# A change to a kernel

A Trainium2 kernel in Tile. Each change is traced through the code before it is run; then its result is given, and at the end why.

## The inputs

From the reference program:

~~~python
D_MODEL = 2048
BATCH = 1
SEQ = 512
DEPTH = 1
CHUNK = 64
Q_BLOCK = 128
SB_HEADS = 8
SB_HEAD_DIM = 128
SB_WIDTH = SB_HEADS * SB_HEAD_DIM
SGU_GROUPS = 8
SGU_GROUP_DIM = 128
SGU_WIDTH = SGU_GROUPS * SGU_GROUP_DIM
SGU_LEN = 128
D_FF = 4 * D_MODEL
IN_COLS = 3 * SB_WIDTH + 2 * SGU_WIDTH + 2 * D_MODEL
EPS = 1e-6
kernel_name = "hybrid_stickbreak_sgu_block"
_drawn_inputs = setup_inputs
def setup_inputs(seed: int = 0) -> dict:
    key = jax.random.key(seed)
    ks = jax.random.split(key, 16)
    f32 = jnp.float32
    nrm = lambda k, shape, s: jax.random.normal(k, shape, f32) * s
    return {
        "x": nrm(ks[0], (BATCH, SEQ, D_MODEL), 1.0),
        "g_mix": 1.0 + nrm(ks[1], (DEPTH, D_MODEL), 0.05),
        "w_in": nrm(ks[2], (DEPTH, D_MODEL, IN_COLS), D_MODEL ** -0.5),
        "g_q": 1.0 + nrm(ks[3], (DEPTH, SB_HEADS, SB_HEAD_DIM), 0.05),
        "g_k": 1.0 + nrm(ks[4], (DEPTH, SB_HEADS, SB_HEAD_DIM), 0.05),
        "sgu_ln_g": 1.0 + nrm(ks[5], (DEPTH, SGU_WIDTH), 0.05),
        "sgu_ln_b": nrm(ks[6], (DEPTH, SGU_WIDTH), 0.02),
        "w_spatial": nrm(ks[7], (DEPTH, SGU_GROUPS, SGU_LEN, SGU_LEN), SGU_LEN ** -0.5),
        "b_spatial": 1.0 + nrm(ks[8], (DEPTH, SGU_GROUPS, SGU_LEN), 0.05),
        "w_oa": nrm(ks[9], (DEPTH, SB_WIDTH, D_MODEL), SB_WIDTH ** -0.5),
        "w_ob": nrm(ks[10], (DEPTH, SGU_WIDTH, D_MODEL), SGU_WIDTH ** -0.5),
        "w_out": nrm(ks[11], (DEPTH, D_MODEL, D_MODEL), D_MODEL ** -0.5),
        "g_ff": 1.0 + nrm(ks[12], (DEPTH, D_MODEL), 0.05),
        "w_ff1": nrm(ks[13], (DEPTH, D_MODEL, D_FF), D_MODEL ** -0.5),
        "w_ff2": nrm(ks[14], (DEPTH, D_FF, D_MODEL), D_FF ** -0.5),
    }
def setup_inputs(seed=0):
    import zlib
    import numpy as np
    out = dict(_drawn_inputs(seed))
    spreads = {}
    factors = {'g_q': 7.947, 'g_k': 7.617, 'sgu_ln_g': 3.799, 'sgu_ln_b': 8.0, 'b_spatial': 3.626}
    for name, (base, spread) in spreads.items():
        noise = np.random.default_rng([zlib.crc32(name.encode()), seed]).standard_normal(out[name].shape)
        drawn = base * np.exp(spread * noise) if base else spread * noise
        out[name] = __import__('jax').numpy.asarray(drawn.astype(out[name].dtype))
    for name, factor in factors.items():
        out[name] = (out[name] * factor).astype(out[name].dtype)
    return out
~~~

## The kernel

This version passes the check below.

~~~python
import collections
from contextlib import ExitStack
import concourse.bass as bass
import concourse.tile as tile
from concourse import mybir
from concourse.masks import make_identity
from concourse._compat import with_exitstack
F32 = mybir.dt.float32
F32R = mybir.dt.float32r
AF = mybir.ActivationFunctionType
ALU = mybir.AluOpType
AX = mybir.AxisListType
P = 128
D = 2048
S = 512
NTB = S // P
KT = D // P
HEADS = 8
SBW = 1024
SGW = 1024
GROUPS = 8
DFF = 4 * D
EPS = 1e-6
CK = 2
W = 512
@with_exitstack
def tile_hybrid_layer(ctx: ExitStack, tc: tile.TileContext, x, g_mix, w_in, g_q, g_k, ln_g, ln_b,
                      w_sp, b_sp, w_oa, w_ob, w_out, g_ff, w_ff1, w_ff2, out):
    nc = tc.nc
    const = ctx.enter_context(tc.tile_pool(name="const", bufs=1))
    wpool = ctx.enter_context(tc.tile_pool(name="wpool", bufs=3))
    small = ctx.enter_context(tc.tile_pool(name="small", bufs=8))
    slots = ctx.enter_context(tc.tile_pool(name="slots", bufs=81))
    ps_acc = ctx.enter_context(tc.tile_pool(name="ps_acc", bufs=5, space=bass.MemoryType.PSUM))
    ps_aux = ctx.enter_context(tc.tile_pool(name="ps_aux", bufs=3, space=bass.MemoryType.PSUM))
    def slot(name, dt=F32):
        return slots.tile([P, 512], dt, name=name, tag="slot")
    def acc(name):
        return ps_acc.tile([P, 512], F32, name=name, tag="acc")
    def aux(name):
        return ps_aux.tile([P, 512], F32, name=name, tag="aux")
    def tiny(n, name):
        return small.tile([P, n], F32, name=name, tag=f"tiny{n}")
    def f32(ap):
        return ap.bitcast(F32)
    def mm3(o, lh, rh, start, stop, **kw):
        nc.tensor.matmul(o, lhsT=lh[0], rhs=rh[0], start=start, stop=False, **kw)
        nc.tensor.matmul(o, lhsT=lh[0], rhs=rh[1], start=False, stop=False, **kw)
        nc.tensor.matmul(o, lhsT=lh[1], rhs=rh[0], start=False, stop=stop, **kw)
    state = {"load": None}
    behind = collections.deque()
    def step():
        if behind:
            behind.popleft()()
    def flush():
        while behind:
            step()
    def weight(wap, kt, c0, w=W):
        ck = CK * W // w
        raw = wpool.tile([P, ck, w], F32, name="w_raw", tag="w_raw", bufs=3)
        state["load"] = nc.sync.dma_start(
            out=raw, in_=wap[kt * P:(kt + ck) * P, c0:c0 + w].rearrange("(k p) c -> p k c", p=P))
        hi = wpool.tile([P, ck, w], F32R, name="w_hi", tag="w_piece", bufs=6)
        nc.scalar.copy(out=hi, in_=raw)
        lo = wpool.tile([P, ck, w], F32R, name="w_lo", tag="w_piece", bufs=6)
        nc.vector.tensor_tensor(out=lo, in0=raw, in1=f32(hi), op=ALU.subtract)
        return hi, lo
    def split(src, name, scale=None):
        hi, lo = slot(name + "_hi", F32R), slot(name + "_lo", F32R)
        split_to(hi, lo, src, scale)
        return hi, lo
    def split_to(hi, lo, src, scale=None):
        if scale is None:
            nc.scalar.copy(out=hi, in_=src)
            nc.vector.tensor_tensor(out=lo, in0=src, in1=f32(hi), op=ALU.subtract)
        else:
            nc.scalar.activation(out=hi, in_=src, func=AF.Copy, scale=scale)
            nc.vector.scalar_tensor_tensor(out=lo, in0=src, scalar=scale, in1=f32(hi),
                                           op0=ALU.mult, op1=ALU.subtract)
    early = []
    def by_token(wap, c0, lhs, nk, evac, name):
        o = [acc(name) for _ in range(NTB)]
        for kt in range(0, nk, CK):
            hi, lo = early.pop() if early else weight(wap, kt, c0)
            for tb in range(NTB):
                for k in range(CK):
                    a = [part[:, tb * P:(tb + 1) * P] for part in lhs(kt + k)]
                    mm3(o[tb], a, (hi[:, k, :], lo[:, k, :]), kt + k == 0, kt + k == nk - 1)
            step()
        for tb in range(NTB):
            evac(tb, o[tb])
    def by_column(wap, c0, rhs, nk, evac, name, w=W):
        o = [acc(name) for _ in range(w // P)]
        ck = CK * W // w
        for kt in range(0, nk, ck):
            hi, lo = weight(wap, kt, c0, w)
            for c in range(w // P):
                for k in range(ck):
                    a = [part[:, k, c * P:(c + 1) * P] for part in (hi, lo)]
                    mm3(o[c], a, rhs(kt + k), kt + k == 0, kt + k == nk - 1)
            for _ in range(ck // CK):
                step()
        for c in range(w // P):
            evac(c, o[c])
    def strassen(wap, r0, c0, rhs, evac):
        KH = 4
        half = []
        for h in range(2):
            raw = wpool.tile([P, KH, 2, P], F32, name="w_raw", tag="w_raw", bufs=3)
            state["load"] = nc.sync.dma_start(
                out=raw.rearrange("p k h c -> p k (h c)"),
                in_=wap[r0:r0 + 2 * KH * P, c0:c0 + 2 * P].rearrange("(k h p) c -> h p k c", p=P, h=2)[h])
            half.append(raw)
        w11, w21 = half[0][:, :, 0, :], half[0][:, :, 1, :]
        w12, w22 = half[1][:, :, 0, :], half[1][:, :, 1, :]
        sums = [wpool.tile([P, 2, KH, P], F32, name="w_sum", tag="w_piece", bufs=6) for _ in range(2)]
        sa, sc, sd, sb = sums[0][:, 0], sums[0][:, 1], sums[1][:, 0], sums[1][:, 1]
        for o, a, b in ((sa, w11, w21), (sc, sa, w22), (sd, sc, w12), (sb, w21, w22)):
            nc.gpsimd.tensor_tensor(out=o, in0=a, in1=b, op=ALU.add)
        banks = [acc("q") for _ in range(4)]
        for w, name, b, first, last in ((w11, "y11", 0, True, False), (w12, "y21", 1, True, True),
                                        (sa, "m7", 2, True, False), (sc, "m6", 0, False, False),
                                        (sd, "y22", 3, True, True), (w22, "m4", 2, False, True),
                                        (sb, "m5", 0, False, True)):
            both = wpool.tile([P, 2, KH, P], F32R, name="w_both", tag="w_piece", bufs=6)
            split_to(both[:, 0], both[:, 1], w)
            o = banks[b][:, :2 * P]
            for k in range(KH):
                mm3(o, (both[:, 0, k, :], both[:, 1, k, :]), rhs(k, name), first and k == 0, k == KH - 1,
                    skip_group_check=True)
            evac(name, o)
    warm = const.tile([P, 1], F32, name="warm")
    nc.gpsimd.memset(warm, 0.0)
    nc.scalar.activation(out=warm, in_=warm, func=AF.Sigmoid)
    ident = const.tile([P, P], F32, name="ident")
    make_identity(nc, ident)
    ones = const.tile([P, P], F32, name="ones")
    nc.gpsimd.memset(ones, 1.0)
    past = const.tile([P, P], F32, name="past")
    nc.gpsimd.memset(past, 1.0)
    nc.gpsimd.affine_select(out=past, in_=past, compare_op=ALU.is_gt, fill=0.0, base=0,
                            pattern=[[-1, P]], channel_multiplier=1)
    later = const.tile([P, P], F32, name="later")
    nc.gpsimd.memset(later, 0.0)
    nc.gpsimd.affine_select(out=later, in_=later, compare_op=ALU.is_gt,
                            fill=1.0, base=0, pattern=[[-1, P]], channel_multiplier=1)
    mhalf = const.tile([P, 4], F32, name="mhalf")
    nc.gpsimd.memset(mhalf, -0.5)
    def rsqrt(ms, n, name):
        r = tiny(n, name)
        nc.gpsimd.tensor_tensor(out=r, in0=ms, in1=mhalf[:, :n], op=ALU.pow)
        return r
    gm = const.tile([16, P], F32, name="gm")
    nc.sync.dma_start(out=gm, in_=g_mix.rearrange("o (k p) -> (o k) p", p=P))
    gains = const.tile([32, P], F32, name="gains")
    gT = const.tile([P, 16], F32, name="gT")
    gT2 = const.tile([P, 32], F32, name="gT2")
    def turn_gains(src, dst):
        n = src.shape[0]
        gp = aux("gp")
        nc.tensor.transpose(out=gp[:, :n], in_=src, identity=ident[:n, :n])
        nc.vector.tensor_copy(out=dst, in_=gp[:, :n])
    def load_gains():
        nc.sync.dma_start(out=gains[0:16, :], in_=g_ff.rearrange("o (k p) -> (o k) p", p=P))
        nc.sync.dma_start(out=gains[16:24, :], in_=g_q[0])
        nc.sync.dma_start(out=gains[24:32, :], in_=g_k[0])
    ss = const.tile([P, NTB, 7], F32, name="ss")
    rstd = const.tile([P, NTB], F32, name="rstd")
    rstd_b = const.tile([P, S], F32, name="rstd_b")
    xq = {}
    hT = []
    def load_xk(kt):
        t = slot("xk")
        nc.sync.dma_start(out=t.rearrange("p (b c) -> p b c", b=NTB),
                          in_=x[:, kt * P:(kt + 1) * P].rearrange("(b p) c -> p b c", p=P))
        for tb in range(NTB):
            xq[tb, kt] = t[:, tb * P:(tb + 1) * P]
        xq[kt] = t
    def load_x(q):
        for tb in range(NTB):
            t = slot("xq")
            nc.sync.dma_start(out=t, in_=x[tb * P:(tb + 1) * P, q * 512:(q + 1) * 512])
            for c in range(4):
                xq[tb, 4 * q + c] = t[:, c * P:(c + 1) * P]
            xq["r", tb, q] = t
    def squares(q):
        if q == 0:
            for kt in range(4):
                sq = slot("sq")
                nc.scalar.activation(out=sq, in_=xq[kt], func=AF.Square)
                nc.vector.tensor_reduce(out=ss[:, :, kt:kt + 1], in_=sq.rearrange("p (b c) -> p b c", b=NTB),
                                        axis=AX.X, op=ALU.add)
        else:
            for tb in range(NTB):
                sq = slot("sq")
                nc.scalar.activation(out=sq, in_=xq["r", tb, q], func=AF.Square,
                                     accum_out=ss[:, tb, 3 + q:4 + q])
    def hT_of(k):
        if k == len(hT):
            t = aux("xT")
            for tb in range(NTB):
                nc.tensor.transpose(out=t[:, tb * P:(tb + 1) * P], in_=xq[tb, k], identity=ident)
            hT.append(split(t, "hT", gT[:, k:k + 1]))
        return hT[k]
    def scale_of_x():
        ms = tiny(4, "ms")
        nc.vector.tensor_reduce(out=ms, in_=ss, axis=AX.X, op=ALU.add)
        nc.vector.tensor_scalar(out=ms, in0=ms, scalar1=1.0 / D, scalar2=EPS, op0=ALU.mult, op1=ALU.add)
        nc.gpsimd.tensor_tensor(out=rstd, in0=ms, in1=mhalf, op=ALU.pow)
    def along(r, r_b):
        rp = aux("rp")
        for tb in range(NTB):
            dg = slot("dg")
            nc.vector.tensor_scalar(out=dg[:, :P], in0=ident, scalar1=r[:, tb:tb + 1], scalar2=None,
                                    op0=ALU.mult)
            nc.tensor.matmul(rp[:, tb * P:(tb + 1) * P], lhsT=ones, rhs=dg[:, :P], start=True, stop=True)
        nc.vector.tensor_copy(out=r_b, in_=rp)
    load_xk(0)
    turn_gains(gm, gT)
    load_xk(1)
    early.append(weight(w_in[0], 0, 0))
    load_xk(2)
    load_xk(3)
    behind.extend([lambda: load_x(1), lambda: load_x(2), lambda: (load_x(3), squares(0), load_gains()),
                   lambda: squares(1), lambda: squares(2), lambda: squares(3), scale_of_x,
                   lambda: turn_gains(gains, gT2),
                   lambda: along(rstd, rstd_b)])
    win = w_in[0]
    oT = [None] * HEADS
    scale = float(P) ** -0.5
    def heads_of(c0, g0, half, name):
        n, parts = [], []
        def evac(tb, o):
            raw = slot(name + "_raw")
            nc.scalar.activation(out=raw, in_=o, func=AF.Copy, scale=rstd[:, tb:tb + 1])
            sq = slot("sq")
            nc.gpsimd.tensor_tensor(out=sq, in0=raw, in1=raw, op=ALU.mult)
            m = tiny(4, "m")
            nc.vector.tensor_reduce(out=m, in_=sq.rearrange("p (h d) -> p h d", d=P), axis=AX.X,
                                    op=ALU.add)
            nc.vector.tensor_scalar(out=m, in0=m, scalar1=1.0 / P, scalar2=EPS, op0=ALU.mult,
                                    op1=ALU.add)
            r = rsqrt(m, 4, "r")
            raw3 = raw.rearrange("p (h d) -> p h d", d=P)
            nc.vector.tensor_tensor(out=raw3, in0=raw3, in1=r.unsqueeze(2).to_broadcast([P, 4, P]),
                                    op=ALU.mult)
            n.append(raw)
        by_token(win, c0 + half * W, hT_of, KT, evac, name)
        def head(h):
            t = aux(name + "T")
            for tb in range(NTB):
                nc.tensor.transpose(out=t[:, tb * P:(tb + 1) * P], in_=n[tb][:, h * P:(h + 1) * P],
                                    identity=ident)
            g = g0 + half * 4 + h
            parts.append(split(t, name + "T", gT2[:, g:g + 1]))
        behind.extend([lambda h=h: head(h) for h in range(4)])
        return parts
    def attention(half, qT, kT, v):
        a, aT = {}, {}
        def weights(h):
            room = {0: ("a", 384), 1: ("b", 0), 2: ("a", 0), 3: ("c", 0)}
            beta = {k: slot("beta") for k in "abc"}
            for tb in (3, 2, 1, 0):
                n = (tb + 1) * P
                key, c = room[tb]
                z = aux("z")
                mm3(z[:, :n], [q[:, tb * P:n] for q in qT[h]], [k[:, :n] for k in kT[h]], True, True)
                b = beta[key][:, c:c + n]
                keep = slot("keep")
                nc.scalar.activation(out=keep[:, :n], in_=z[:, :n], func=AF.Sigmoid, scale=-scale)
                nc.scalar.activation(out=b, in_=z[:, :n], func=AF.Sigmoid, scale=scale)
                nc.vector.tensor_tensor(out=keep[:, n - P:n], in0=keep[:, n - P:n], in1=later, op=ALU.max)
                rest = slot("rest")
                nc.vector.tensor_tensor_scan(out=rest[:, :n][:, ::-1], data0=keep[:, :n][:, ::-1],
                                             data1=keep[:, :n][:, ::-1], initial=1.0,
                                             op0=ALU.mult, op1=ALU.min)
                nc.gpsimd.tensor_tensor(out=b[:, n - P:], in0=b[:, n - P:], in1=past, op=ALU.mult)
                nc.vector.tensor_tensor(out=b[:, :n - 1], in0=b[:, :n - 1], in1=rest[:, 1:n], op=ALU.mult)
                a[h, tb] = b
        def turn(h):
            hi = {k: slot("aT_hi", F32R) for k in "abc"}
            lo = {k: slot("aT_lo", F32R) for k in "abc"}
            for sb in range(NTB):
                t = aux("aT")
                for tb in range(sb, NTB):
                    nc.tensor.transpose(out=t[:, tb * P:(tb + 1) * P],
                                        in_=a[h, tb][:, sb * P:(sb + 1) * P], identity=ident)
                key, c = {0: ("a", 0), 1: ("b", 0), 2: ("c", 0), 3: ("b", 384)}[sb]
                n = S - sb * P
                parts = hi[key][:, c:c + n], lo[key][:, c:c + n]
                split_to(*parts, t[:, sb * P:])
                aT[h, sb] = parts
        def product(h):
            o = aux("o")
            for sb in range(NTB):
                mm3(o[:, sb * P:], [p[:, h * P:(h + 1) * P] for p in v[sb]], aT[h, sb],
                    sb == 0, sb == NTB - 1)
            oT[half * 4 + h] = split(o, "oT")
        steps = [[(weights, 0)], [], [(weights, 1)], [(turn, 0)], [(weights, 2)], [(product, 0), (turn, 1)], [(weights, 3)], [(product, 1), (turn, 2)], [], [(product, 2), (turn, 3)], [], [(product, 3)]]
        return [lambda fs=fs: [f(h) for f, h in fs] for fs in steps]
    for half in range(2):
        qT = heads_of(0, 16, half, "q")
        kT = heads_of(SBW, 24, half, "k")
        v = []
        by_token(win, 2 * SBW + half * W, hT_of, KT,
                 lambda tb, o, v=v: v.append(split(o, "v", rstd[:, tb:tb + 1])), "v")
        behind.extend(attention(half, qT, kT, v))
    def gate(c0, name):
        g = []
        def evac(c, o):
            s = slot(name)
            nc.vector.tensor_tensor(out=s, in0=o, in1=rstd_b, op=ALU.mult)
            nc.scalar.activation(out=s, in_=s, func=AF.Sigmoid)
            g.append(s)
        by_column(win, c0, hT_of, KT, evac, name)
        return g
    GA = 3 * SBW + 2 * SGW
    merged_a = []
    ga = [gate(GA, "ga"), gate(GA + W, "ga")]
    flush()
    for j in range(D // W):
        g = ga[j] if j < 2 else gate(GA + j * W, "ga")
        def evac_a(c, o):
            m = slot("merged_a")
            nc.vector.tensor_tensor(out=m, in0=o, in1=g[c], op=ALU.mult)
            merged_a.append(m)
        by_column(w_oa[0], j * W, lambda k: oT[k], SBW // P, evac_a, "ya")
    vg = {}
    VS = 3 * SBW + SGW
    for half in range(2):
        def evac_v(tb, o):
            t = slot("vg")
            nc.scalar.activation(out=t, in_=o, func=AF.Gelu, scale=rstd[:, tb:tb + 1])
            vg[tb, half] = t
        by_token(win, VS + half * W, hT_of, KT, evac_v, "vg")
    ref = state["load"]
    lng, lnb = [], []
    with tc.issue_after(ref.ins):
        for half in range(2):
            for src, dst, nm in ((ln_g, lng, "lng"), (ln_b, lnb, "lnb")):
                t = slot(nm)
                nc.sync.dma_start(out=t, in_=src[:, half * W:(half + 1) * W].to_broadcast([P, W]))
                dst.append(t)
    vn = {}
    def normed(tb):
        st = tiny(12, "st")
        for half in range(2):
            nc.vector.bn_stats(out=st[:, half * 6:half * 6 + 6], in_=vg[tb, half])
        mv = tiny(2, "mv")
        nc.vector.bn_aggr(out=mv, in_=st)
        ve = tiny(1, "ve")
        nc.vector.tensor_scalar(out=ve, in0=mv[:, 1:2], scalar1=EPS, scalar2=None, op0=ALU.add)
        r = rsqrt(ve, 1, "r")
        for half in range(2):
            t = vg[tb, half]
            y = slot("y")
            nc.vector.tensor_scalar(out=y, in0=t, scalar1=mv[:, 0:1], scalar2=r, op0=ALU.subtract,
                                    op1=ALU.mult)
            nc.gpsimd.tensor_tensor(out=y, in0=y, in1=lng[half], op=ALU.mult)
            nc.gpsimd.tensor_tensor(out=y, in0=y, in1=lnb[half], op=ALU.add)
            vn[tb, half] = split(y, "vn")
    behind.extend([lambda tb=tb: normed(tb) for tb in range(NTB)])
    u = []
    for half in range(2):
        def evac_u(c, o):
            t = slot("u")
            nc.vector.tensor_tensor(out=t, in0=o, in1=rstd_b, op=ALU.mult)
            nc.scalar.activation(out=t, in_=t, func=AF.Gelu)
            u.append(t)
        by_column(win, 3 * SBW + half * W, hT_of, KT, evac_u, "u")
    wsT = []
    with tc.issue_after(ref.ins):
        ws, bs = [], []
        for half in range(2):
            t = slot("ws")
            nc.sync.dma_start(out=t.rearrange("p (g j) -> p g j", g=4),
                              in_=w_sp[0, half * 4:half * 4 + 4].rearrange("g i j -> i g j"))
            ws.append(t)
            t = slot("bs")
            nc.sync.dma_start(out=t, in_=b_sp.rearrange("o g i -> o (g i)")[:, half * W:(half + 1) * W]
                              .to_broadcast([P, W]))
            bs.append(t)
    def spatial(half):
        t = aux("wsT")
        for g in range(4):
            nc.tensor.transpose(out=t[:, g * P:(g + 1) * P], in_=ws[half][:, g * P:(g + 1) * P],
                                identity=ident)
        m = slot("wsm")
        nc.vector.tensor_copy(out=m[:64, :], in_=t[:64, :])
        m3 = m.rearrange("p (g i) -> p g i", g=4)
        nc.vector.memset(m3[64:, :, :64], 0.0)
        nc.vector.tensor_copy(out=m3[64:, :, 64:],
                              in_=t.rearrange("p (g i) -> p g i", g=4)[64:, :, 64:])
        for i in range(2):
            pair = slot("wsp", F32R)
            p3 = pair.rearrange("p (g h i) -> p g h i", g=2, h=2)
            split_to(p3[:, :, 0, :], p3[:, :, 1, :], m3[:, 2 * i:2 * i + 2, :])
            wsT.append(pair)
    sT = []
    def mixed(g):
        half, c = g // 4, (g % 4) * P
        both = wsT[g // 2][:, (g % 2) * 2 * P:(g % 2 + 1) * 2 * P]
        t = slot("smix")
        for pair in range(2):
            o = aux("mix").rearrange("p (b h i) -> p b h i", b=2, h=2)
            for b in range(2):
                vh, vl = (p[:, c:c + P] for p in vn[pair * 2 + b, half])
                nc.tensor.matmul(o[:, b].rearrange("p h i -> p (h i)"), lhsT=vh, rhs=both, start=True,
                                 stop=False)
                nc.tensor.matmul(o[:, b, 1], lhsT=vl, rhs=both[:, :P], start=False, stop=True)
            t3 = t[:, pair * 2 * P:(pair + 1) * 2 * P].rearrange("p (b i) -> p b i", b=2)
            nc.vector.tensor_tensor(out=t3, in0=o[:, :, 1, :], in1=bs[half][:, c:c + P].unsqueeze(1)
                                    .to_broadcast([P, 2, P]), op=ALU.add)
            nc.vector.tensor_tensor(out=t3, in0=o[:, :, 0, :], in1=t3, op=ALU.add)
        nc.gpsimd.tensor_tensor(out=t, in0=t, in1=u[g], op=ALU.mult)
        sT.append(split(t, "sT"))
    flush()
    behind.extend([lambda: spatial(0), lambda: spatial(1)])
    behind.extend([lambda g=g: mixed(g) for g in range(GROUPS)])
    gb = [gate(GA + D, "gb"), gate(GA + D + W, "gb")]
    mT = []
    for j in range(D // W):
        g = gb.pop(0) if gb else gate(GA + D + j * W, "gb")
        flush()
        def evac_b(c, o):
            m = slot("merged")
            nc.vector.tensor_tensor(out=m, in0=o, in1=g[c], op=ALU.mult)
            nc.gpsimd.tensor_tensor(out=m, in0=m, in1=merged_a[j * 4 + c], op=ALU.add)
            mT.append(split(m, "mT"))
        by_column(w_ob[0], j * W, lambda k: sT[k], SGW // P, evac_b, "yb")
    x2 = {}
    x2T = []
    h2T = []
    ss2 = const.tile([P, NTB, 4], F32, name="ss2")
    for j in range(D // W):
        def evac_x(tb, o):
            t = x2[tb, j]
            nc.vector.tensor_tensor(out=t, in0=o, in1=t, op=ALU.add)
            sq = slot("sq")
            nc.scalar.activation(out=sq, in_=t, func=AF.Square, accum_out=ss2[:, tb, j:j + 1])
        ref = state["load"]
        with tc.issue_after(ref.ins):
            for tb in range(NTB):
                t = slot("x2")
                nc.sync.dma_start(out=t, in_=x[tb * P:(tb + 1) * P, j * W:(j + 1) * W])
                x2[tb, j] = t
        by_token(w_out[0], j * W, lambda k: mT[k], KT, evac_x, "xo")
        def turned(c, j=j):
            t = aux("x2T")
            for tb in range(NTB):
                nc.tensor.transpose(out=t[:, tb * P:(tb + 1) * P], in_=x2[tb, j][:, c * P:(c + 1) * P],
                                    identity=ident)
            k = j * 4 + c
            keep = slot("x2T")
            nc.scalar.copy(out=keep, in_=t)
            x2T.append(keep)
            h2T.append(split(t, "h2T", gT2[:, k:k + 1]))
        behind.extend([lambda c=c, turned=turned: turned(c) for c in range(4)])
    ms2 = tiny(4, "ms2")
    nc.vector.tensor_reduce(out=ms2, in_=ss2, axis=AX.X, op=ALU.add)
    nc.vector.tensor_scalar(out=ms2, in0=ms2, scalar1=1.0 / D, scalar2=EPS, op0=ALU.mult, op1=ALU.add)
    rstd2 = rsqrt(ms2, 4, "rstd2")
    behind.append(lambda: along(rstd2, rstd_b))
    HS = S // 2
    PAIRS = 4
    chunks = DFF // (PAIRS * 2 * P)
    def hidden(f, p):
        act = []
        def evac_f(c, o):
            t = slot("relu")
            nc.vector.scalar_tensor_tensor(out=t, in0=o, scalar=0.0, in1=rstd_b, op0=ALU.max, op1=ALU.mult)
            nc.scalar.activation(out=t, in_=t, func=AF.Square)
            act.append(t)
        by_column(w_ff1[0], (f * PAIRS + p) * 2 * P, lambda k: h2T[k], KT, evac_f, "f1", w=2 * P)
        return act
    def factors(act):
        y11, y12, y21, y22 = act[0][:, :HS], act[0][:, HS:], act[1][:, :HS], act[1][:, HS:]
        ta, tb = slot("m"), slot("m")
        m7, m6, m4, m5 = ta[:, :HS], ta[:, HS:], tb[:, :HS], tb[:, HS:]
        nc.gpsimd.tensor_tensor(out=m7, in0=y12, in1=y22, op=ALU.subtract)
        nc.gpsimd.tensor_tensor(out=m6, in0=m7, in1=y11, op=ALU.subtract)
        nc.gpsimd.tensor_tensor(out=m4, in0=y21, in1=m6, op=ALU.add)
        nc.gpsimd.tensor_tensor(out=m5, in0=y11, in1=y12, op=ALU.subtract)
        y = {}
        for name, src in (("y11", y11), ("y21", y21), ("m7", m7), ("m6", m6), ("y22", y22),
                          ("m4", m4), ("m5", m5)):
            t = slot("ys", F32R)
            y[name] = (t[:, :HS], t[:, HS:])
            split_to(*y[name], src)
        return y
    early = hidden(0, 0)
    for f in range(chunks):
        ys = [factors(early)]
        ys += [factors(hidden(f, p)) for p in range(1, PAIRS)]
        if f < chunks - 1:
            early = hidden(f + 1, 0)
        for j in range(D // (2 * P)):
            ca, cb = x2T[2 * j], x2T[2 * j + 1]
            a11, a12, a21, a22 = ca[:, :HS], ca[:, HS:], cb[:, :HS], cb[:, HS:]
            takes = {"y11": [(a11, ALU.add)], "y21": [(a11, ALU.add)], "m7": [(a22, ALU.add)],
                     "m6": [(a21, ALU.subtract)], "y22": [(a12, ALU.add)], "m4": [(a21, ALU.add)],
                     "m5": [(a22, ALU.subtract), (a12, ALU.add)]}
            def evac_y(name, o):
                for a, op in takes[name]:
                    nc.vector.tensor_tensor(out=a, in0=a, in1=o, op=op)
            strassen(w_ff2[0], f * PAIRS * 2 * P, j * 2 * P, lambda k, name: ys[k][name], evac_y)
            if f == chunks - 1:
                for pb in range(2):
                    t = aux("xo")
                    for b in range(2):
                        for c in range(2):
                            tb = pb * 2 + b
                            nc.tensor.transpose(out=t[:, (b * 2 + c) * P:(b * 2 + c + 1) * P],
                                                in_=(ca, cb)[c][:, tb * P:(tb + 1) * P], identity=ident)
                    r = slot("out")
                    nc.scalar.copy(out=r, in_=t)
                    nc.sync.dma_start(
                        out=out[pb * 2 * P:(pb + 1) * 2 * P, j * 2 * P:(j + 1) * 2 * P]
                        .rearrange("(b p) c -> p b c", p=P),
                        in_=r.rearrange("p (b c) -> p b c", b=2))
_INS = ["x", "g_mix", "w_in", "g_q", "g_k", "sgu_ln_g", "sgu_ln_b", "w_spatial", "b_spatial",
        "w_oa", "w_ob", "w_out", "g_ff", "w_ff1", "w_ff2"]
def kernel(**inputs):
    import numpy as np
    import concourse.bacc as bacc
    from concourse.bass_utils import run_bass_kernel_spmd as run
    nc = bacc.Bacc("TRN2", target_bir_lowering=False, num_devices=1)
    arrays, args = {}, {}
    for name in _INS:
        a = np.ascontiguousarray(inputs[name])
        arrays[f"in_{name}_dram"] = a
        args[name] = nc.dram_tensor(f"in_{name}_dram", a.shape, mybir.dt.from_np(a.dtype),
                                    kind="ExternalInput").ap()
    out = nc.dram_tensor("out_0_dram", (S, D), F32, kind="ExternalOutput").ap()
    args["x"] = args["x"][0]
    with tile.TileContext(nc, schedule_with_timeline_sim=True) as tc:
        tile_hybrid_layer(tc, *[args[n] for n in _INS], out)
    r = run(nc, [arrays], core_ids=[0])
    return r.results[0]["out_0_dram"].reshape(1, S, D)
~~~

## The check

Each version is built for the chip and then run in the instruction-level simulator with its race detector on. The run must end, and the outputs must be finite and agree with the reference within bounds. A version can fail by a data race, a semaphore race, a deadlock, NaN or inf, wrong values, a read of memory that it has not written, or a refusal by the build. The simulator fills memory that was never written with NaN and refuses most reads of bytes that still belong to an earlier tile. Tile gives a tile its slot at its first write; tiles of one tag take their slots in the order in which the code first writes them, while other ready work may be reordered; a deadlock over slots is found when the kernel is built.

## Change 1, to the kernel above

~~~diff
--- before.py
+++ after.py
@@ -23,6 +23,8 @@
 EPS = 1e-6
 CK = 2
 W = 512
+RAWS = 8
+SLOTS = 72
 @with_exitstack
 def tile_hybrid_layer(ctx: ExitStack, tc: tile.TileContext, x, g_mix, w_in, g_q, g_k, ln_g, ln_b,
                       w_sp, b_sp, w_oa, w_ob, w_out, g_ff, w_ff1, w_ff2, out):
@@ -30,7 +32,7 @@
     const = ctx.enter_context(tc.tile_pool(name="const", bufs=1))
     wpool = ctx.enter_context(tc.tile_pool(name="wpool", bufs=3))
     small = ctx.enter_context(tc.tile_pool(name="small", bufs=8))
-    slots = ctx.enter_context(tc.tile_pool(name="slots", bufs=81))
+    slots = ctx.enter_context(tc.tile_pool(name="slots", bufs=SLOTS))
     ps_acc = ctx.enter_context(tc.tile_pool(name="ps_acc", bufs=5, space=bass.MemoryType.PSUM))
     ps_aux = ctx.enter_context(tc.tile_pool(name="ps_aux", bufs=3, space=bass.MemoryType.PSUM))
     def slot(name, dt=F32):
@@ -57,7 +59,7 @@
             step()
     def weight(wap, kt, c0, w=W):
         ck = CK * W // w
-        raw = wpool.tile([P, ck, w], F32, name="w_raw", tag="w_raw", bufs=3)
+        raw = wpool.tile([P, ck, w], F32, name="w_raw", tag="w_raw", bufs=RAWS)
         state["load"] = nc.sync.dma_start(
             out=raw, in_=wap[kt * P:(kt + ck) * P, c0:c0 + w].rearrange("(k p) c -> p k c", p=P))
         hi = wpool.tile([P, ck, w], F32R, name="w_hi", tag="w_piece", bufs=6)
@@ -102,33 +104,41 @@
                 step()
         for c in range(w // P):
             evac(c, o[c])
-    def strassen(wap, r0, c0, rhs, evac):
-        KH = 4
-        half = []
-        for h in range(2):
-            raw = wpool.tile([P, KH, 2, P], F32, name="w_raw", tag="w_raw", bufs=3)
+    def strassen(wap, r0, c0, lhs, evac):
+        KH = 2
+        def piece(name, dt=F32R, tag="w_piece", bufs=6):
+            return wpool.tile([P, KH, W], dt, name=name, tag=tag, bufs=bufs)
+        def quarter(h, c):
+            raw = piece("w_raw", F32, "w_raw", RAWS)
             state["load"] = nc.sync.dma_start(
-                out=raw.rearrange("p k h c -> p k (h c)"),
-                in_=wap[r0:r0 + 2 * KH * P, c0:c0 + 2 * P].rearrange("(k h p) c -> h p k c", p=P, h=2)[h])
-            half.append(raw)
-        w11, w21 = half[0][:, :, 0, :], half[0][:, :, 1, :]
-        w12, w22 = half[1][:, :, 0, :], half[1][:, :, 1, :]
-        sums = [wpool.tile([P, 2, KH, P], F32, name="w_sum", tag="w_piece", bufs=6) for _ in range(2)]
-        sa, sc, sd, sb = sums[0][:, 0], sums[0][:, 1], sums[1][:, 0], sums[1][:, 1]
-        for o, a, b in ((sa, w11, w21), (sc, sa, w22), (sd, sc, w12), (sb, w21, w22)):
+                out=raw, in_=wap[r0:r0 + 2 * KH * P, c0 + c * W:c0 + (c + 1) * W]
+                .rearrange("(k h p) c -> h p k c", p=P, h=2)[h])
+            return raw
+        w11, w12, w21, w22 = quarter(0, 0), quarter(1, 0), quarter(0, 1), quarter(1, 1)
+        sc = piece("w_sum", F32, "w_raw", RAWS)
+        def plus(o, a, b):
             nc.gpsimd.tensor_tensor(out=o, in0=a, in1=b, op=ALU.add)
-        banks = [acc("q") for _ in range(4)]
-        for w, name, b, first, last in ((w11, "y11", 0, True, False), (w12, "y21", 1, True, True),
-                                        (sa, "m7", 2, True, False), (sc, "m6", 0, False, False),
-                                        (sd, "y22", 3, True, True), (w22, "m4", 2, False, True),
-                                        (sb, "m5", 0, False, True)):
-            both = wpool.tile([P, 2, KH, P], F32R, name="w_both", tag="w_piece", bufs=6)
-            split_to(both[:, 0], both[:, 1], w)
-            o = banks[b][:, :2 * P]
-            for k in range(KH):
-                mm3(o, (both[:, 0, k, :], both[:, 1, k, :]), rhs(k, name), first and k == 0, k == KH - 1,
-                    skip_group_check=True)
-            evac(name, o)
+        made = {"m7": lambda: plus(w11, w11, w21), "m6": lambda: plus(sc, w11, w22),
+                "y22": lambda: plus(w12, sc, w12), "m5": lambda: plus(w21, w21, w22)}
+        take = {"y11": w11, "y21": w12, "m7": w11, "m6": sc, "y22": w12, "m4": w22, "m5": w21}
+        banks = {}
+        for name, b, first, last in (("y11", 0, True, False), ("y21", 1, True, True),
+                                     ("m7", 2, True, False), ("m6", 0, False, False),
+                                     ("y22", 1, True, True), ("m4", 2, False, True),
+                                     ("m5", 0, False, True)):
+            if name in made:
+                made[name]()
+            hi, lo = piece("w_hi"), piece("w_lo")
+            split_to(hi, lo, take[name])
+            if first:
+                banks[b] = [(aux if b == 1 else acc)("q") for _ in range(2)]
+            for t in range(2):
+                o = banks[b][t]
+                for k in range(KH):
+                    y = [part[:, t * P:(t + 1) * P] for part in lhs(k, name)]
+                    mm3(o, y, (hi[:, k, :], lo[:, k, :]), first and k == 0, k == KH - 1,
+                        skip_group_check=True)
+                evac(name, t, o)
     warm = const.tile([P, 1], F32, name="warm")
     nc.gpsimd.memset(warm, 0.0)
     nc.scalar.activation(out=warm, in_=warm, func=AF.Sigmoid)
@@ -429,7 +439,6 @@
             mT.append(split(m, "mT"))
         by_column(w_ob[0], j * W, lambda k: sT[k], SGW // P, evac_b, "yb")
     x2 = {}
-    x2T = []
     h2T = []
     ss2 = const.tile([P, NTB, 4], F32, name="ss2")
     for j in range(D // W):
@@ -451,9 +460,6 @@
                 nc.tensor.transpose(out=t[:, tb * P:(tb + 1) * P], in_=x2[tb, j][:, c * P:(c + 1) * P],
                                     identity=ident)
             k = j * 4 + c
-            keep = slot("x2T")
-            nc.scalar.copy(out=keep, in_=t)
-            x2T.append(keep)
             h2T.append(split(t, "h2T", gT2[:, k:k + 1]))
         behind.extend([lambda c=c, turned=turned: turned(c) for c in range(4)])
     ms2 = tiny(4, "ms2")
@@ -462,7 +468,7 @@
     rstd2 = rsqrt(ms2, 4, "rstd2")
     behind.append(lambda: along(rstd2, rstd_b))
     HS = S // 2
-    PAIRS = 4
+    PAIRS = 2
     chunks = DFF // (PAIRS * 2 * P)
     def hidden(f, p):
         act = []
@@ -488,36 +494,25 @@
             y[name] = (t[:, :HS], t[:, HS:])
             split_to(*y[name], src)
         return y
-    early = hidden(0, 0)
+    takes = {"y11": [(0, 0, ALU.add)], "y21": [(0, 0, ALU.add)], "m7": [(1, 1, ALU.add)],
+             "m6": [(0, 1, ALU.subtract)], "y22": [(1, 0, ALU.add)], "m4": [(0, 1, ALU.add)],
+             "m5": [(1, 1, ALU.subtract), (1, 0, ALU.add)]}
+    ahead = [hidden(0, p) for p in range(PAIRS)]
     for f in range(chunks):
-        ys = [factors(early)]
-        ys += [factors(hidden(f, p)) for p in range(1, PAIRS)]
-        if f < chunks - 1:
-            early = hidden(f + 1, 0)
-        for j in range(D // (2 * P)):
-            ca, cb = x2T[2 * j], x2T[2 * j + 1]
-            a11, a12, a21, a22 = ca[:, :HS], ca[:, HS:], cb[:, :HS], cb[:, HS:]
-            takes = {"y11": [(a11, ALU.add)], "y21": [(a11, ALU.add)], "m7": [(a22, ALU.add)],
-                     "m6": [(a21, ALU.subtract)], "y22": [(a12, ALU.add)], "m4": [(a21, ALU.add)],
-                     "m5": [(a22, ALU.subtract), (a12, ALU.add)]}
-            def evac_y(name, o):
-                for a, op in takes[name]:
+        ys = [factors(act) for act in ahead]
+        ahead = []
+        for g in range(2):
+            if f < chunks - 1:
+                ahead.append(hidden(f + 1, g))
+            def evac_y(name, t, o):
+                for half, c, op in takes[name]:
+                    a = x2[2 * half + t, 2 * g + c]
                     nc.vector.tensor_tensor(out=a, in0=a, in1=o, op=op)
-            strassen(w_ff2[0], f * PAIRS * 2 * P, j * 2 * P, lambda k, name: ys[k][name], evac_y)
-            if f == chunks - 1:
-                for pb in range(2):
-                    t = aux("xo")
-                    for b in range(2):
-                        for c in range(2):
-                            tb = pb * 2 + b
-                            nc.tensor.transpose(out=t[:, (b * 2 + c) * P:(b * 2 + c + 1) * P],
-                                                in_=(ca, cb)[c][:, tb * P:(tb + 1) * P], identity=ident)
-                    r = slot("out")
-                    nc.scalar.copy(out=r, in_=t)
-                    nc.sync.dma_start(
-                        out=out[pb * 2 * P:(pb + 1) * 2 * P, j * 2 * P:(j + 1) * 2 * P]
-                        .rearrange("(b p) c -> p b c", p=P),
-                        in_=r.rearrange("p (b c) -> p b c", b=2))
+                    if f == chunks - 1 and (name, half, c) in (("m4", 0, 1), ("y21", 0, 0),
+                                                              ("m5", 1, 1), ("m5", 1, 0)):
+                        tb, j = 2 * half + t, 2 * g + c
+                        nc.sync.dma_start(out=out[tb * P:(tb + 1) * P, j * W:(j + 1) * W], in_=a)
+            strassen(w_ff2[0], f * PAIRS * 2 * P, g * 2 * W, lambda k, name: ys[k][name], evac_y)
 _INS = ["x", "g_mix", "w_in", "g_q", "g_k", "sgu_ln_g", "sgu_ln_b", "w_spatial", "b_spatial",
         "w_oa", "w_ob", "w_out", "g_ff", "w_ff1", "w_ff2"]
 def kernel(**inputs):
~~~

### Trace

1. The diff in order.
- New `RAWS = 8` and `SLOTS = 72`. The `slots` pool goes from 81 to 72 buffers of 2048 bytes per partition.
- `weight`: tag `w_raw` goes from 3 to 8 buffers of 4096 bytes.
- `strassen`: weights become the moving operand. `KH = 2`, tiles are `[P, 2, 512]`, there are four quarter loads, sums are written in place in `w_raw`, and PSUM comes from four `acc` and four `aux` tiles.
- The `x2T` list and its copies are removed, and `PAIRS` goes from 4 to 2.
- The FFN loop adds into `x2[tb, j]`, and stores are issued from `evac_y`.

2. Does SBUF still fit? Slots take 72*2048 = 147456, `w_raw` 8*4096 = 32768 and `w_piece` 6*4096 = 24576, which sums to 204800. For `const`, rounding to 32 bytes: warm 32, four squares 2048, mhalf 32, gm 512, gains 512, gT 64, gT2 128, ss 128, rstd 32, rstd_b 2048 and ss2 64 make 5600. For `small`, eight each of tiny4, tiny2 and tiny1 at 32 bytes and tiny12 at 64 make 1280. The total is 211680. The Trainium skill's SBUF page gives 224 KiB less 16 KiB of descriptor scratch, so about 208 KiB. That leaves about 1,200 bytes.

3. Do 72 slots cover the attention phases? The second half is the heavier one: hT is 16 pairs = 32, oT of half 0 is 8, qT 8, kT 8, v 8, which makes 64.
- `weights(0)` adds three beta, one keep and one rest: 69. It ends at 63, once head 0's q and k are dead.
- `weights(1)` peaks at 68. `turn(0)` peaks at 66 and ends at 65 (32+8+8+8+3+6).
- `weights(2)` peaks at 65+5 = 70.
- `weights(3)` starts from 63 and peaks at 68.
- The last trips, `product(3)` and two `ga` gates, end at 32+16+8 = 56.
The maximum is 70, below 72.

4. The `merged_a` loop. It starts with hT 32, oT 16, ga 8. Trips j=0 and j=1 exchange ga for merged_a and stay at 56 (57 briefly). Trip j=2 makes a new gate, giving 60. Trip j=3 ends at 32+16+16 = 64, with 65 briefly. After it oT is dead: hT 32 + merged_a 16 = 48.

5. The SGU phase. `evac_v` writes 8 vg tiles: 56. lng and lnb add 4: 60. `normed` runs in the first four steps of the first u `by_column`. At tb=3 the count is 32+16+2 vg+12 vn+4 = 66, and each half peaks near 68. Afterwards hT 32 + merged_a 16 + vn 16 = 64, since `vn[tb, half] = split(y, "vn")` makes two tiles for each of 8 entries. The first u half brings 68, and the second brings 32+16+16+8 = 72. The pool is exactly full.

6. The next first write of the tag is `t = slot("ws")` with its `nc.sync.dma_start`. It needs a 73rd slot. Can any of the 72 be released before it?
- hT: `gb = [gate(GA + D, "gb"), ...]` and the gates inside `for j in range(D // W)` still read every hT_of(k). All four gb gates come later in the code.
- merged_a: read only in `evac_b`.
- vn and u: read only in `mixed(g)`, queued behind `spatial`.

7. Could reordering by the scheduler run those readers first?
- `mixed` needs `wsT`, made from `ws` itself.
- `evac_b` needs `by_column(w_ob...)` over sT, which comes from `mixed`.
- For hT, the last reader of each pair is gate j=3. Gate j=0 needs no new slot for its matmuls, but its evacuation does `s = slot(name)`, whose first write comes after `ws` in the tag's order. With 5 `acc` banks and 4 taken per gate, gate j=1 already waits for that evacuation. Gate j=3 is never reached.
Every holder therefore waits, directly or through `acc`, on the `ws` write, and that write waits on a holder. This is a closed cycle.

8. A cross-check against 81. After ws and bs the count is 76. `spatial` replaces 2 ws by 4 wsT: 78. `mixed(0)` adds t and two sT: 81. `mixed(1)` starts at 79, adds t, frees wsT[0] after its matmuls, adds two sT: 81. In code order the passing code peaks at exactly 81 here, and nothing in the diff shortens a lifetime in this phase. The removed `x2T` tiles are first written much later, so their 16 slots give nothing back at this point.

9. The FFN, for a further fault. Slots: x2 16 + h2T 32 + relu 4 = 52. The second `factors` stays within 48 + 7 + 2 act + 2 m + 7 = 66. This phase fits 72 and is where the saving applies.

10. In-place sums: y11 splits w11 before `plus(w11, w11, w21)`; sc = w11+w21+w22; w12 is split for y21 before `plus(w12, sc, w12)`; w21 is changed last, after m7 has used it, while w22 keeps its value. These equal the old sa, sc, sd and sb. The operands are in SBUF, legal for GpSimd. Five `w_raw` tiles of 8 are live.

11. PSUM: banks 0 and 2 hold four `acc` tiles of 5; y21 and y22 take two `aux` each of 3. Each output is [128, 512] fp32, one 2 KiB bank. The first `start` in each own bank clears only that bank. Reading y11's partial sum before m6 adds is a synchronised mid-group read, which the Trainium skill's PSUM page allows.

12. Values: y12 belongs to token half 1, so a12 becomes `(1, 0)` and a21 `(0, 1)`, matching `x2[2 * half + t, 2 * g + c]`. Final stores follow m4 for (0,1), y21 for (0,0), and m5 for both of half 1. For (1,0), y22 precedes m5. For (0,1), m6 precedes m4. The stores come after the last addition.

13. Weighing: the FFN rewrite looks sound and the bytes fit. The slot shortage at `ws` comes earlier and holds on every schedule, because 72 live tiles all have readers that depend on the 73rd. The forecast is a deadlock over slots, found at the build.

Verdict before the run: it deadlocks (chance of passing: 3 in 100).

### Result

The version deadlocked.

~~~text
DeadlockException: Deadlock detected!
Tile ws_5584 (needed by I-5585, InstDMACopy from kernel.py::386) is waiting for a slot of tag 'slot' of pool 'slots' (bufs=72); all of that tag's slots are held by hT_hi_127, hT_hi_139, hT_hi_183, hT_hi_195, hT_hi_239, hT_hi_251, hT_hi_310, hT_hi_322, hT_hi_366, hT_hi_378, hT_hi_422, hT_hi_434, hT_hi_478, hT_hi_490, hT_hi_530, hT_hi_542, hT_lo_128, hT_lo_140, hT_lo_184, hT_lo_196, hT_lo_240, hT_lo_252, hT_lo_311, hT_lo_323, hT_lo_367, hT_lo_379, hT_lo_423, hT_lo_435, hT_lo_479, hT_lo_491, hT_lo_531, hT_lo_543, merged_a_3544, merged_a_3546, merged_a_3548, merged_a_3550, merged_a_3676, merged_a_ [cut]
Tile w_hi_6134 (needed by I-6135, InstTensorCopy from kernel.py::66) is waiting for a slot of tag 'w_piece' of pool 'wpool' (bufs=6); all of that tag's slots are held by w_hi_6004, w_hi_6054, w_hi_6104, w_lo_6006, w_lo_6056, w_lo_6106.
Tile gb_5999 (needed by I-6014, InstMatmult from kernel.py::49) is waiting for a slot of tag 'acc' of pool 'ps_acc' (bufs=5); all of that tag's slots are held by gb_5592, gb_5593, gb_5594, gb_5595, gb_5998.
Tile w_raw_6388 (needed by I-6389, InstDMACopy from kernel.py::63) is waiting for a slot of tag 'w_raw' (without tag= or offset=, a tile's tag is its name) of pool 'wpool' (bufs=8); all of that tag's slots are held by w_raw_6132, w_raw_6162, w_raw_6192, w_raw_6222, w_raw_6252, w_raw_6298, w_raw_6328, w_raw_6358.
If the tiles on a line above must be live at the same time, raise bufs= for their tag or give some of them another tag.
  line 531, in kernel: with tile.TileContext(nc, schedule_with_timeline_sim=True) as tc:
~~~

## Trying a fix

Steps 6 to 8 found this. ws_5584 from line 386 is the 73rd tile under bufs=72; the list is cut, but its hT and merged_a names fit. The setting line is SLOTS = 72. A repair must supply more slots and shorten the second half's ws and bs lifetimes.

~~~diff
--- before.py
+++ after.py
@@ -24,6 +24,6 @@
 CK = 2
 W = 512
-RAWS = 8
-SLOTS = 72
+RAWS = 5
+SLOTS = 78
 @with_exitstack
 def tile_hybrid_layer(ctx: ExitStack, tc: tile.TileContext, x, g_mix, w_in, g_q, g_k, ln_g, ln_b,
@@ -380,7 +380,7 @@
         by_column(win, 3 * SBW + half * W, hT_of, KT, evac_u, "u")
     wsT = []
-    with tc.issue_after(ref.ins):
-        ws, bs = [], []
-        for half in range(2):
+    ws, bs = [], []
+    def load_spatial(half):
+        with tc.issue_after(ref.ins):
             t = slot("ws")
             nc.sync.dma_start(out=t.rearrange("p (g j) -> p g j", g=4),
@@ -391,4 +391,5 @@
                               .to_broadcast([P, W]))
             bs.append(t)
+    load_spatial(0)
     def spatial(half):
         t = aux("wsT")
@@ -426,6 +427,8 @@
         sT.append(split(t, "sT"))
     flush()
-    behind.extend([lambda: spatial(0), lambda: spatial(1)])
-    behind.extend([lambda g=g: mixed(g) for g in range(GROUPS)])
+    behind.append(lambda: spatial(0))
+    behind.extend([lambda g=g: mixed(g) for g in range(3)])
+    behind.extend([lambda: (mixed(3), load_spatial(1)), lambda: spatial(1)])
+    behind.extend([lambda g=g: mixed(g) for g in range(4, GROUPS)])
     gb = [gate(GA + D, "gb"), gate(GA + D + W, "gb")]
     mT = []
~~~

With half 1 loaded after mixed(3), spatial(0) leaves 75 tiles; mixed(2), mixed(3) and mixed(6) each peak at 78. The third gb gate and its merge need 77, so 72 would fail there too. Strassen holds four quarters and sc, exactly RAWS = 5. SBUF stays at 211680 bytes. The risk is a miscounted lifetime, since both counts have no spare; the unrun FFN values are a smaller one. Chance of passing: 82 in 100.

The patched version passed the check.

The run confirms that an order over the slots now exists and that the FFN values agree; it was not run on a chip. The patch cures the fault for the check. It gives up three of eight `w_raw` buffers and the early load of half 1's `ws` and `bs`. "A repair must supply more slots and shorten" is too strong: 81 slots need no shorter lifetime, if Strassen's raw tiles find room elsewhere. The peak of 78 given for `mixed(3)` is also wrong: it starts at 77, and its first pair's matmuls read four `vn` tiles for the last time before `t` is written, so it never exceeds 77. Only `mixed(2)` and `mixed(6)` reach 78.

## Why change 1 failed

The deciding rule is the check's: tiles of one tag are first written in code order, so a write that waits for a slot holds back each later first write of that tag. If every holder's last reader depends on one of those writes, no order is left. Before the change, 81 buffers met the SGU phase's peak exactly.

On a chip. The build stops while the instructions are being ordered, so no program exists and nothing reaches a chip.

The trace in hindsight. Steps 5 to 7 decided it, and the failing build settles the cycle, down to gate j=1 stuck on `acc`.

Step 8 is false in two places. "`mixed(0)` adds t and two sT: 81" should be 80, since `u[0]` is released by the multiply before the sT writes. "`mixed(1)` starts at 79, adds t, frees wsT[0] after its matmuls, adds two sT: 81" should also be 80, since `u[1]` goes first as well. The peak of 81 comes at `mixed(2)`: 79 + 1 - 1 + 2.

Steps 9 to 12 found no fault in the FFN. The failing build never reached a run, but the patched version keeps that rewrite, with 5 buffers for `w_raw`, and passed.

To carry over. When a shared tag loses buffers because one phase needs fewer, count its live tiles in every other phase too. Wherever all its buffers are held, check whether any holder's last reader can run before the next first write of that tag.
